# A change to a kernel

A Trainium2 kernel in raw Bass. Each change is traced through the code before it is run; then its result is given, and at the end why.

## The inputs

From the reference program:

~~~python
D_MODEL = 1024
BATCH = 1
SEQ = 256
DEPTH = 2
DEC_BATCH = 8
DEC_SEQ = 1
PAST_LEN = 2048
PAGE_SIZE = 128
N_A_LAYERS = DEPTH // 2
N_B_LAYERS = DEPTH - N_A_LAYERS
N_DENSE = (DEPTH + 1) // 2
N_MOE = DEPTH // 2
POOL_WINDOWS = (2, 4, 8, 16)
N_POOL_GROUPS = len(POOL_WINDOWS)
POOL_GROUP = D_MODEL // N_POOL_GROUPS
POOL_STATE = max(POOL_WINDOWS) - 1
ATTN_GROUPS = ((128, 1), (512, 4), (2048, 16))
N_ATTN_GROUPS = len(ATTN_GROUPS)
N_KV_HEADS = 16
HEAD_DIM = D_MODEL // N_KV_HEADS
N_Q_HEADS = N_ATTN_GROUPS * N_KV_HEADS
MAX_WINDOW = max(w for w, _ in ATTN_GROUPS)
BLK = 128
ROPE_THETA = 10000.0
D_FF = 2816
N_EXPERTS = 8
TOP_K = 2
D_FF_EXPERT = 3584
EPS = 1e-6
kernel_name = "yoco_pool_dilated_attn_step"
_drawn_inputs = setup_inputs
def setup_inputs(seed: int = 0) -> dict:
    key = jax.random.key(seed)
    ks = iter(jax.random.split(key, 48))
    D = D_MODEL
    def nrm(shape, scale=1.0):
        return scale * jax.random.normal(next(ks), shape, jnp.float32)
    def gain(shape):
        return 1.0 + 0.05 * nrm(shape)
    kv_buf = min(MAX_WINDOW, PAST_LEN)
    kv_width = N_KV_HEADS * HEAD_DIM
    return {
        "x_prompt": nrm((BATCH, SEQ, D)),
        "x_sample": nrm((DEC_BATCH, DEC_SEQ, D)),
        "state_pool": nrm((DEC_BATCH, N_A_LAYERS, POOL_STATE, D)),
        "cache_k": nrm((DEC_BATCH, kv_buf, N_KV_HEADS, HEAD_DIM)),
        "cache_v": nrm((DEC_BATCH, kv_buf, N_KV_HEADS, HEAD_DIM)),
        "c_prompt": nrm((BATCH, D)),
        "c_sample": nrm((DEC_BATCH, D)),
        "ada_mix_w": nrm((DEPTH, D, 3 * D), 0.5 * D ** -0.5),
        "ada_mix_b": nrm((DEPTH, 3 * D), 0.02),
        "g_pre_mix": gain((DEPTH, D)),
        "g_post_mix": gain((DEPTH, D)),
        "pool_w": nrm((N_A_LAYERS, N_POOL_GROUPS, POOL_GROUP, POOL_GROUP), POOL_GROUP ** -0.5),
        "pool_scale": 1.0 + 0.1 * nrm((N_A_LAYERS, D)),
        "g_kv": gain((D,)),
        "w_kv": nrm((D, 2 * kv_width), D ** -0.5),
        "w_q": nrm((N_B_LAYERS, D, N_Q_HEADS * HEAD_DIM), D ** -0.5),
        "w_o": nrm((N_B_LAYERS, kv_width, D), kv_width ** -0.5),
        "ada_ffn_w": nrm((DEPTH, D, 3 * D), 0.5 * D ** -0.5),
        "ada_ffn_b": nrm((DEPTH, 3 * D), 0.02),
        "g_pre_ffn": gain((DEPTH, D)),
        "g_post_ffn": gain((DEPTH, D)),
        "ffn_w1": nrm((N_DENSE, D, D_FF), D ** -0.5),
        "ffn_w3": nrm((N_DENSE, D, D_FF), D ** -0.5),
        "ffn_w2": nrm((N_DENSE, D_FF, D), D_FF ** -0.5),
        "router_w": nrm((N_MOE, D, N_EXPERTS), D ** -0.5),
        "router_b": nrm((N_MOE, N_EXPERTS), 0.01),
        "moe_w1": nrm((N_MOE, N_EXPERTS, D, D_FF_EXPERT), D ** -0.5),
        "moe_w3": nrm((N_MOE, N_EXPERTS, D, D_FF_EXPERT), D ** -0.5),
        "moe_w2": nrm((N_MOE, N_EXPERTS, D_FF_EXPERT, D), D_FF_EXPERT ** -0.5),
    }
def setup_inputs(seed=0):
    import zlib
    import numpy as np
    out = dict(_drawn_inputs(seed))
    spreads = {}
    factors = {'router_b': 3.006}
    for name, (base, spread) in spreads.items():
        noise = np.random.default_rng([zlib.crc32(name.encode()), seed]).standard_normal(out[name].shape)
        drawn = base * np.exp(spread * noise) if base else spread * noise
        out[name] = __import__('jax').numpy.asarray(drawn.astype(out[name].dtype))
    for name, factor in factors.items():
        out[name] = (out[name] * factor).astype(out[name].dtype)
    return out
~~~

## The kernel

This version passes the check below. Parts that the changes do not touch are left out, as marked.

~~~python
from contextlib import ExitStack
import concourse.bass as bass
from concourse import mybir
F32 = mybir.dt.float32
F32R = mybir.dt.float32r
I32 = mybir.dt.int32
ALU = mybir.AluOpType
ACT = mybir.ActivationFunctionType
X = mybir.AxisListType.X
P = 128
D = 1024
KC = D // P
T = 256
NB = 8
HALVES = (slice(0, KC // 2), slice(KC // 2, KC))
NT = T + NB
# ... lines 17 to 24 left out
NE = 8
# ... lines 26 to 28 left out
SCALE = HD ** -0.5
RING = 7
PAIRS = 3
SLAB = 2048
# ... lines 33 to 38 stand in the diff
    at = 0
    for name, n in (("cos", NT), ("sin", NT), ("mask", NG * 256), ("cnt", 4 * 16), ("ident", P), ("rot", P),
                    ("before", P), ("ones", P), ("iota", SLOTS * PASSES), ("tri", NE * NE), ("eps", 1), ("slot", 4), ("head", H)):
        CONST[name] = (at, at + n)
        at += n
    return at
NCONST = _lay()
IOTA_KEPT = CONST["iota"][0] + NE
IOTA_LEFT = CONST["iota"][1] - IOTA_KEPT
# ... lines 48 to 52 left out
def slab_plan():
    plan = []
    ada = [[("ada", s, r, 4, c, 512) for c in range(0, 3 * D, 512) for r in (0, 4)] for s in range(4)]
    plan += ada[0] + ada[1]
    for c in range(0, FF, 256):
        plan += [("w1", 0, 0, KC, c, 256), ("w3", 0, 0, KC, c, 256)]
    for c in range(0, D, 256):
        plan += [("w2", 0, r, min(8, FB - r), c, 256) for r in range(0, FB, 8)]
    plan += ada[2]
    lin = [("wq", 0, 0, KC, c, 256) for c in range(0, NG * D, 256)]
# ... lines 63 to 71 left out
def yoco_step(nc, w, o):
# ... lines 73 to 92 left out
    with ExitStack() as ctx:
# ... lines 94 to 102 left out
        def over(name, other, skip, shape, dt):
            return nc.alloc_sbuf_tensor_at(name, shape, dt, offset=placed[other] + 4 * skip)
        def sem(name):
            return ctx.enter_context(nc.semaphore(name))
        wide = [ctx.enter_context(nc.psum_tensor(f"wide{i}", [P, 1024], F32)) for i in range(4)]
        bank = [wide[i // 2][:, 512 * (i % 2):512 * (i % 2 + 1)] for i in range(8)]
        ring = sb("ring", [P, RING, SLAB])
        w_hi = sb("w_hi", [P, PAIRS, SLAB], F32R)
        w_lo = sb("w_lo", [P, PAIRS, SLAB], F32R)
        const = sb("const", [P, NCONST - IOTA_LEFT])
# ... lines 113 to 117 left out
        cos, sin, ident, rot, before, ones, iota = (cst(n) for n in ("cos", "sin", "ident", "rot", "before", "ones", "iota"))
        one1 = ones[:, 0:1]
        eps1 = cst("eps")
# ... lines 121 to 123 left out
        xT = sb("xT", [P, KC, NT])
# ... lines 125 to 127 left out
        ada = sb("ada", [P, 4, 24, 1 + NB])
# ... lines 129 to 148 left out
        def at(offset, *shape):
            n = 1
            for s in shape:
                n *= s
            assert offset + n <= PHASE, (offset, shape)
            v = phase[:, offset:offset + n]
            if len(shape) == 2:
                v = v.rearrange("p (a b) -> p a b", a=shape[0])
            if len(shape) == 3:
                v = v.rearrange("p (a b c) -> p a b c", a=shape[0], b=shape[1])
            if len(shape) == 4:
                v = v.rearrange("p (a b c d) -> p a b c d", a=shape[0], b=shape[1], c=shape[2])
            return v
# ... lines 162 to 191 left out
        hflat = hT[:, :, :].rearrange("p a b -> p (a b)")
# ... lines 193 to 210 left out
        x2tok = at(3072, 3, D)
        gtok = at(6144, 2, D)
        xe_hi = over("xe_hi", "phase", 8192, [P, KC, SLOTS], F32R)
        xe_lo = over("xe_lo", "phase", 9216, [P, KC, SLOTS], F32R)
        xg = hflat[:, 0:D]
        ye = mflat[:, 0:D]
        gsel = mflat[0:1 + NB, D:D + P]
        grow = at(10240, D)[0:1 + NB, :]
        upT_hi = [over(f"upT_hi{i}", "tT", 1024 * i, [P, 4, P], F32R) for i in range(2)]
        upT_lo = [over(f"upT_lo{i}", "tT", 1024 * i + 512, [P, 4, P], F32R) for i in range(2)]
# ... lines 221 to 226 left out
        gate = at(11360, 3, NE)
# ... lines 228 to 231 left out
        gpair = at(11464, 2, 3)
        r_a = at(11472, 3, NE, NE)
        r_b = at(11664, 3, NE, NE)
# ... lines 235 to 240 stand in the diff
        y_rows = [nc.dram_tensor(f"y_rows{i}", (n, D), F32).ap() for i, n in enumerate(ROWS)]
        slab_in = [sem(f"slab_in{i}") for i in range(RING)]
        hi_done, lo_done = sem("hi_done"), sem("lo_done")
# ... lines 244 to 251 left out
        act_step, dve_step, pool_step = sem("act_step"), sem("dve_step"), sem("pool_step")
# ... lines 253 to 278 left out
            "lg_summed", "lg_max", "lg_exp", "sel_ready", "pos_summed"))
        ht_turned, ht_taken = sem("ht_turned"), sem("ht_taken")
        x2_turned, x2_taken = sem("x2_turned"), sem("x2_taken")
        gate_turned, gate_rows, gate_spread, gate_taken = (sem(n) for n in ("gate_turned", "gate_rows", "gate_spread", "gate_taken"))
# ... lines 283 to 290 stand in the diff
        out_done, moved_up = sem("out_done"), sem("moved_up")
        k_rows, v_rows, n_rows, ps_rows = sem("k_rows"), sem("v_rows"), sem("n_rows"), sem("ps_rows")
        def slab_source(item):
            name, k, r, nr, c, ncol = item
            a = {"ada": lambda: (w["ada_mix_w"], w["ada_ffn_w"])[k % 2][k // 2], "w1": lambda: w["ffn_w1"][0],
# ... lines 296 to 302 left out
        def slab_view(n):
            name, k, r, nr, c, ncol = plan[n]
            return ring[:, n % RING, 0:nr * ncol].rearrange("p (k n) -> p k n", k=nr)
# ... lines 306 to 308 left out
        def expert_source(e, m, j, half):
            if m == 2:
                rows = slice(512 * j + 256 * half, 512 * j + 256 * (half + 1))
                return w["moe_w2"][0, bass.ds(e, 1), rows, :].rearrange("a (k p) n -> p (a k) n", p=P)
            return w[f"moe_w{m}"][0, bass.ds(e, 1), 512 * half:512 * (half + 1), 512 * j:512 * (j + 1)].rearrange("a (k p) n -> p (a k) n", p=P)
# ... lines 314 to 328 left out
        def _(sp):
            sp.dma_start(const[:, 0:IOTA_KEPT], w["shape_constants"][:, 0:IOTA_KEPT]).then_inc(in_const, 16)
            sp.dma_start(const[:, IOTA_KEPT:NCONST - IOTA_LEFT], w["shape_constants"][:, IOTA_KEPT + IOTA_LEFT:NCONST]).then_inc(in_const, 16)
# ... lines 332 to 351 left out
            for n, item in enumerate(plan):
                if n >= RING:
                    slab_free(n - RING)
                if item[0] in ("ck", "cv"):
                    rows = w["cache_k" if item[0] == "ck" else "cache_v"]
# ... lines 357 to 385 left out
            for q, n in enumerate((P, P, NB)):
                sp.wait_ge(y_done, q + 1)
                rows = o["y_sample"][:, 0, :] if q == 2 else o["y_prompt"][0, P * q:P * (q + 1), :]
                sp.dma_start(rows, fout[0:n, q, :]).then_inc(out_done, 16)
            sp.wait_ge(out_done, 16 * 5)
        @block.tensor
        def _(pe):
# ... lines 393 to 401 left out
            pe.transpose(bank[0][:, 96:176], vrow2[:, :], ident[0:80, 0:80]).then_inc(vec_turned, 1)
# ... lines 403 to 537 left out
            def spread(t):
                g = t // NB
                rows = slice(32 * g, 32 * (g + 1))
# ... lines 541 to 565 left out
            def sample_weights():
# ... lines 567 to 571 left out
                pe.matmul(bank[5][:, 0:P], pnewb, ident, start=True, stop=True).then_inc(pn_spread, 1)
# ... lines 573 to 619 left out
            late, early = slice(P, 2 * P), slice(0, P)
            even, odd = slice(0, HD), slice(HD, 2 * HD)
            def score_step(p, step):
                whole, part, b0, b1 = ((even, odd, 0, 5), (odd, even, 2, 4))[step]
# ... lines 624 to 701 left out
            for c, n in ((0, P), (1, P), (2, NB)):
                for k in range(KC):
                    pe.matmul(bank[0][0:n, NE * c:NE * (c + 1)], hT[:, k, P * c:P * c + n], rw[:, k, :], start=(k == 0), stop=False)
                mm = pe.matmul(bank[0][0:n, NE * c:NE * (c + 1)], ones[0:1, 0:n], rb[0:1, :], start=False, stop=True)
            mm.then_inc(lg_summed, 1)
            for k in range(KC):
                if k >= 2:
                    pe.wait_ge(ht_taken, k - 1)
                for c, n in ((0, P), (1, P), (2, NB)):
                    mm = pe.transpose(bank[2 + k % 2][0:n, P * c:P * (c + 1)], hT[:, k, c * P:c * P + n], ident)
                mm.then_inc(ht_turned, 1)
            pe.wait_ge(sel_ready, 1)
            rows = (P, P, NB)
            for c in range(3):
                for k in range(c + 1):
                    n = rows[k]
                    pe.matmul(bank[1][0:rows[c], NE * c:NE * (c + 1)], (before if k == c else ones)[0:n, 0:rows[c]], sel[0:n, k, :],
                              start=(k == 0), stop=(k == c))
            for k in range(3):
                mm = pe.matmul(bank[1][:, 3 * NE:4 * NE], ones[0:rows[k], :], sel[0:rows[k], k, :], start=(k == 0), stop=(k == 2))
            mm.then_inc(pos_summed, 1)
            for k in range(KC):
                if k >= 2:
                    pe.wait_ge(x2_taken, k - 1)
                for c, n in ((0, P), (1, P), (2, NB)):
                    mm = pe.transpose(bank[4 + k % 2][0:n, P * c:P * (c + 1)], xT[:, k, c * P:c * P + n], ident)
                mm.then_inc(x2_turned, 1)
            for k in range(KC):
                mm = pe.transpose(bank[6 + k // 4][0:1 + NB, P * (k % 4):P * (k % 4 + 1)], ada[:, 3, 16 + k, :], ident)
            mm.then_inc(gate_turned, 1)
            pe.wait_ge(gate_rows, 1)
            pe.wait_ge(x2_taken, KC)
            for q in range(2):
                cols = slice(512 * q, 512 * (q + 1))
# ... lines 736 to 741 stand in the diff
                pe.wait_ge(x_in, e * 16 + 16 * (c * NE + ahead + 1))
                if c and not ahead:
                    pe.wait_ge(xe_ready, c * NE)
                for k in range(KC):
                    mm = pe.transpose(bank[k // 4][:, P * (k % 4):P * (k % 4 + 1)], xg[:, P * k:P * (k + 1)], ident)
                    if k % 4 == 3:
                        mm.then_inc(xe_turned, 1)
            def expert(e, c, last):
                def weights(m, j, half, rows):
                    k = eslabs.index((m, j, half))
                    pe.wait_ge(lo_done, e * PER_E + (NSPLIT + c * NE * PER_E + k + 1))
                    return [t[:, (NSPLIT + k) % PAIRS, :].rearrange("p (k n) -> p k n", k=rows) for t in (w_hi, w_lo)]
                def count(per, k):
                    return e * per + (c * NE * per + k)
                def product(m, j, bk):
                    for half in range(2):
                        hi, lo = weights(m, j, half, 4)
                        for i in range(4):
                            k = 4 * half + i
                            mm = three(bank[bk][0:SLOTS, :], (xe_hi[:, k, :], xe_lo[:, k, :]), (hi[:, i, :], lo[:, i, :]), k == 0, k == KC - 1)
# ... lines 762 to 768 left out
                def down(j, between=None):
                    pe.wait_ge(upT_ready, count(FCH, j + 2))
                    if j == 0:
                        pe.wait_ge(y0_copied, count(1, 1))
                        pe.wait_ge(y1_copied, count(1, 1))
                    for half in range(2):
                        hi, lo = weights(2, j, half, 2)
                        for i in range(2):
                            for q in range(2):
                                cols = slice(512 * q, 512 * (q + 1))
                                mm = three(bank[6 + q][0:SLOTS, :], (upT_hi[j % 2][:, 2 * half + i, :], upT_lo[j % 2][:, 2 * half + i, :]),
# ... lines 780 to 793 left out
                if not last:
                    turn_rows(e, c, 1)
                down(FCH - 1)
            def experts(c):
                turn_rows(0, c, 0)
                with pe.Fori(0, NE - 1) as e:
# ... lines 800 to 805 stand in the diff
                    experts(c)
        @block.scalar
        def _(act):
            steps = [0]
            def link(ins):
                steps[0] += 1
                ins.then_inc(act_step, 1)
                act.wait_ge(act_step, steps[0])
            split_to = [0]
            def high(i):
# ... lines 816 to 820 left out
                act.activation(w_hi[:, i % PAIRS, 0:size], ring[:, n % RING, 0:size], ACT.Copy).then_inc(hi_done, 1)
# ... lines 822 to 825 left out
            def ada_rows(s, j):
# ... lines 827 to 829 left out
                act.activation(arow[:, j % 2, :], bank[2 + j % 2][:, :], ACT.Copy).then_inc(arow_ready, 1)
# ... lines 831 to 834 left out
            def norm(i, src):
                for hf, ks in enumerate(HALVES):
                    act.wait_ge(norm_in, 2 * i + hf + 1)
                    act.activation(tT[:, ks, :], src[:, ks, :], ACT.Square).then_inc(sq_ready, 1)
                act.wait_ge(norm_summed, i + 1)
                act.activation(std[:, :], bank[7][:, 0:NT], ACT.Sqrt, bias=eps1, scale=1.0 / D).then_inc(std_ready, 1)
            def pool_out():
                for i in range(KC):
                    act.wait_ge(pool_summed, i + 1)
                    act.activation(mT[:, i, :], bank[i % 2][:, 0:NT], ACT.Copy, scale=vec2[:, 72 + i:73 + i]).then_inc(pool_taken, 1)
# ... lines 845 to 866 left out
            def operand_high(n, out, src):
                for hf, ks in enumerate(HALVES):
                    act.wait_ge(h_ready, 2 * n - 1 + hf)
                    act.activation(out[:, ks, :], src[:, ks, :], ACT.Copy).then_inc(act_hi, 1)
            operand_high(1, tHi, hT)
            i0 = firsts[("w1", 0)]
            def g_high(c):
                for i in (2 * c, 2 * c + 1):
                    act.wait_ge(fup_done, i + 1)
                    act.activation(gHi[:, i, :], g_new[:, i % 4, :], ACT.Copy).then_inc(g_hi, 1)
# ... lines 877 to 900 left out
            def query_high(g):
                rows = slice(32 * g, 32 * (g + 1))
# ... lines 903 to 906 left out
            def pick(t):
                rows = slice(32 * (t // NB), 32 * (t // NB + 1))
# ... lines 909 to 911 left out
                act.activation(q_pick[rows, t % 2, :], ident[rows, col:col + 1].to_broadcast([32, P]), ACT.Copy).then_inc(picked, 1)
# ... lines 913 to 917 left out
            for c in range(LIN):
                act.wait_ge(pair_used, i_lin + c + 1)
                for m in range(2):
                    src = bank[2 * (c % 2) + m][:, 0:NT]
                    r = 2 * c + m
                    if c >= LIN - 4:
                        act.activation(vraw[:, r - 2 * (LIN - 4), :], src, ACT.Copy).then_inc(lin_raw, 1)
# ... lines 925 to 927 left out
                    act.activation(rawT[:, r % 4, :], src, ACT.Copy, scale=(SCALE if c < 4 * NG else 1.0)).then_inc(lin_raw, 1)
# ... lines 929 to 937 left out
                if c == LIN - 2:
                    act.wait_ge(s_turned, 1)
                    act.dma_start(const[:, MASK:MASK + NG * 256], w["shape_constants"][:, MASK:MASK + NG * 256]).then_inc(in_mask, 16)
                    act.wait_ge(s_max, 1)
                    act.activation(s_soft, s_soft, ACT.Exp, bias=s_stat[:, 0:1], accum_out=s_stat[:, 1:2]).then_inc(s_exp, 1)
# ... lines 943 to 947 left out
            act.activation(mask_r[:, :, :], mask, ACT.Copy).then_inc(mask_ready, 1)
# ... lines 949 to 962 left out
            def whole_exp(p, n):
# ... lines 964 to 966 left out
                act.activation(sm[n][:, :, 0:T], wide[n][:, 0:768].rearrange("p (g k) -> p g k", g=NG), ACT.Exp,
                               bias=p_stat[:, p % 2, 0, 2 * n:2 * n + 1], accum_out=p_stat[:, p % 2, 1, 2 * n:2 * n + 1]).then_inc(a_exp, 1)
            def early_exp(p, n):
# ... lines 970 to 972 left out
                act.activation(sm[n][:, :, T:T + P], bank[4 + n][:, 0:384].rearrange("p (g k) -> p g k", g=NG), ACT.Exp,
                               bias=p_stat[:, p % 2, 0, 2 * n + 1:2 * n + 2], accum_out=p_stat[:, p % 2, 1, 2 * n + 1:2 * n + 2]).then_inc(a_exp, 1)
            def columns_out(p, n):
# ... lines 976 to 978 left out
                act.activation(p_T[n], bank[6][:, 0:384], ACT.Copy).then_inc(a_copied, 1)
            def values_high(p):
                act.wait_ge(a_out, p + 1)
                act.activation(hLo[:, p, 0:T], bank[7][:, 0:T], ACT.Copy).then_inc(a_hi, 1)
            for p in range(KC + 2):
# ... lines 984 to 986 left out
                if p == 1:
                    act.wait_ge(sv_summed, 1)
                    act.wait_ge(n_rows, 32)
                    act.activation(hLo[:, :, T:NT], small[:, :, :], ACT.Copy).then_inc(sv_hi, 1)
# ... lines 991 to 1004 left out
            for c in range(4):
                highs(i0 + c + PAIRS)
                act.wait_ge(pair_used, i0 + c + 1)
                for m in range(2):
                    act.activation(woT[:, 2 * c + m, :], bank[((2, 3), (4, 5))[c % 2][m]][:, 0:NT], ACT.Copy).then_inc(wo_taken, 1)
            for j in range(6):
# ... lines 1011 to 1013 left out
                if j == 2:
                    norm(6, xT)
# ... lines 1016 to 1019 left out
            for k in range(KC):
                act.wait_ge(ht_turned, k + 1)
                act.activation(htok[:, 0:2, P * k:P * (k + 1)], bank[2 + k % 2][:, 0:256].rearrange("p (c n) -> p c n", c=2), ACT.Copy)
                act.activation(htok[0:NB, 2, P * k:P * (k + 1)], bank[2 + k % 2][0:NB, 256:384], ACT.Copy).then_inc(ht_taken, 1)
            for k in range(KC):
# ... lines 1025 to 1030 stand in the diff
            def high(e, c, k):
                slot, ahead = (NPRE + k) % RING, k // PER_E
                act.wait_ge(pair_used, e * PER_E + (NSPLIT + c * NE * PER_E + k - PAIRS + 1))
                act.wait_ge(slab_in[slot], e * (16 * len(use[slot])) + (
                    before_experts[slot] + 16 * ((c * NE + ahead) * len(use[slot]) + use[slot].index(k % PER_E) + 1)))
                act.activation(w_hi[:, (NSPLIT + k) % PAIRS, :], ring[:, slot, :], ACT.Copy).then_inc(hi_done, 1)
            def gathered_high(e, c, ahead):
                act.wait_ge(xe_turned, e * 2 + (2 * (c * NE + ahead) + 2))
                for q in range(2):
                    ins = act.activation(xe_hi[:, 4 * q:4 * q + 4, :], bank[q][:, :].rearrange("p (k n) -> p k n", k=4), ACT.Copy)
                ins.then_inc(xe_hi_ready, 1)
            def expert(e, c, last):
                def count(per, k):
                    return e * per + (c * NE * per + k)
                def turned_high(j):
                    act.wait_ge(up_turned, count(FCH, j + 1))
                    act.activation(upT_hi[j % 2][:, :, :], bank[5][:, :].rearrange("p (k n) -> p k n", k=4), ACT.Copy).then_inc(upT_hi_ready, 1)
                for k, (m, j, half) in enumerate(eslabs):
                    if (m, j, half) == (2, FCH - 2, 0):
                        turned_high(FCH - 1)
                    if k + PAIRS < PER_E or not last:
                        high(e, c, k + PAIRS)
                    if (m, half) == (1, 1):
                        act.wait_ge(pair_used, used_by(e, c, 1, j))
                        act.wait_ge(up_ready, count(FCH, j + 1))
                        act.activation(up_s[0:SLOTS, :], bank[3][0:SLOTS, :], ACT.Silu).then_inc(silu_done, 1)
                        if j >= 1:
                            turned_high(j - 1)
                    if (m, j, half) == (2, FCH - 2, 1):
                        if not last:
                            gathered_high(e, c, 1)
                act.wait_ge(pair_used, used_by(e, c, 2, FCH - 1))
                act.wait_ge(y_free, count(1, 1))
                act.activation(ye[0:SLOTS, 0:512], bank[6][0:SLOTS, :], ACT.Copy).then_inc(y0_copied, 1)
# ... lines 1065 to 1069 left out
                    expert(e, c, False)
                expert(NE - 1, c, True)
            experts(0)
            overflow = act.value_load(flag[0:1, 0:1], min_val=0, max_val=1)
# ... lines 1074 to 1084 stand in the diff
            steps = [0]
            def link(ins):
                steps[0] += 1
                ins.then_inc(dve_step, 1)
                dve.wait_ge(dve_step, steps[0])
# ... lines 1090 to 1095 left out
            dve.tensor_reduce(fold[:, :], ident.rearrange("p (a b) -> p b a", a=4)[:, 0:9, :], X, ALU.add).then_inc(fold_ready, 1)
            dve.tensor_reduce(cst("head"), ident.rearrange("p (a r) -> p r a", a=8), X, ALU.add)
            for f in range(2):
                dve.tensor_reduce(slot8[:, 4 * f:4 * (f + 1)], ident.rearrange("p (i f r) -> p f i r", f=2, r=16)[:, f], X, ALU.add)
# ... lines 1100 to 1104 left out
            for k in range(KC):
                dve.wait_ge(x_turned, k + 1)
                dve.tensor_copy(xT[:, k, :], bank[2 + k % 2][:, 0:NT]).then_inc(x_taken, 1)
            dve.wait_ge(x_taken, KC)
            dve.sem_inc(norm_in, 2)
# ... lines 1110 to 1116 left out
            def ada_take(s, kind, layer):
# ... lines 1118 to 1126 left out
                dve.sem_inc(ada_taken, 1)
# ... lines 1128 to 1136 left out
            def modulate(s, out, ks, done, src=None):
# ... lines 1138 to 1142 left out
                if done is not None:
                    dve.sem_inc(done, 1)
            def residual(s, ks, done):
# ... lines 1146 to 1149 left out
                if done is not None:
                    dve.sem_inc(done, 1)
# ... lines 1152 to 1174 left out
            dve.sem_inc(pm_ready, 1)
            for hf in range(2):
                dve.wait_ge(pool_taken, KC // 2 * (hf + 1))
                dve.sem_inc(norm_in, 1)
# ... lines 1179 to 1201 left out
            for c in range(FB // 2):
# ... lines 1203 to 1205 left out
                for m in range(2):
# ... lines 1207 to 1210 left out
                    dve.tensor_tensor(g_new[:, i % 4, :], bank[4 * (c % 2) + 2 + m][:, 0:NT], silu_up[:, i % 2, :], ALU.mult).then_inc(fup_done, 1)
# ... lines 1212 to 1220 left out
            for hf in range(2):
                dve.wait_ge(fdn_taken, KC // 2 * (hf + 1))
                dve.sem_inc(norm_in, 1)
# ... lines 1224 to 1236 left out
            def rope(r):
# ... lines 1238 to 1241 left out
                dve.tensor_tensor(out, out, rot_a, ALU.add).then_inc(rot_done, 1)
                dve.wait_ge(rot_done, r + 1)
            def query_low(g):
                rows = slice(32 * g, 32 * (g + 1))
# ... lines 1246 to 1250 left out
            def key_sums(t):
                dve.wait_ge(k_halved, t + 1)
                dve.tensor_reduce(s_scores[:, t // NB, H * (t % NB):H * (t % NB + 1)],
                                  k_prod[t % 2].rearrange("p (h d) -> p h d", d=HD)[:, :, 0:HD // 2], X, ALU.add).then_inc(k_summed, 1)
# ... lines 1255 to 1266 left out
            def key_input():
                dve.wait_ge(act_lo, 4)
                for ks in HALVES:
# ... lines 1270 to 1273 left out
                    dve.sem_inc(h_ready, 1)
            def own_keys():
# ... lines 1276 to 1285 left out
                dve.sem_inc(pair_ready, 1)
            def sample_softmax():
# ... lines 1288 to 1293 left out
                dve.tensor_scalar(s_soft, s_soft, s_stat[:, 2:3], None, ALU.mult).then_inc(s_prob, 1)
# ... lines 1295 to 1337 left out
            def whole_max(p, n):
                dve.tensor_reduce(p_stat[:, p % 2, 0, 2 * n:2 * n + 1], wide[n][:, 0:768], X, ALU.max, negate=True).then_inc(a_max, 1)
            def early_max(p, n):
                dve.tensor_reduce(p_stat[:, p % 2, 0, 2 * n + 1:2 * n + 2], bank[4 + n][:, 0:384], X, ALU.max, negate=True).then_inc(a_max, 1)
            def weight(p, n):
# ... lines 1343 to 1345 left out
                dve.tensor_scalar(p_sum[n][:, T:T + P], p_sum[n][:, T:T + P], p_stat[:, p % 2, 2, 2 * n + 1:2 * n + 2], None, ALU.mult).then_inc(a_norm, 1)
# ... lines 1347 to 1382 left out
            for hf in range(2):
                dve.wait_ge(wo_taken, KC // 2 * (hf + 1))
                dve.sem_inc(norm_in, 1)
# ... lines 1386 to 1400 left out
            rows = (P, P, NB)
# ... lines 1402 to 1412 left out
            dve.sem_inc(sel_ready, 1)
# ... lines 1414 to 1424 left out
            for c in range(1, PASSES):
                link(dve.tensor_tensor(r_a[:, :, 0, :], r_a[:, :, 0, :], r_a[:, :, 1 + c, :], ALU.add))
            for i in range(2):
                ins = dve.tensor_tensor(r_b[:, :, i, :], r_a[:, :, 0, :], picks[:, i], ALU.mult)
            link(ins)
            for i in range(2):
                ins = dve.tensor_reduce(rowsum[:, i, :], r_b[:, :, i, :], X, ALU.add)
            link(ins)
            dve.tensor_copy(row[:, 0], rowsum).then_inc(row_ready, 1)
            link(dve.tensor_scalar(r_d, rowsum, ROWS[0] - 0.5, 4.0 * (ROWS[0] + ROWS[1]), ALU.is_lt, ALU.mult))
            link(dve.tensor_tensor(r_d, r_d, rowsum, ALU.add))
            dve.tensor_scalar(row[:, 1], r_d, -float(ROWS[0]), None, ALU.add).then_inc(row_ready, 1)
            dve.wait_ge(lg_exp, 1)
            link(dve.tensor_tensor(r_c, r_c, sel, ALU.mult))
            link(dve.tensor_reduce(r_s[:, :, 1:2], r_c, X, ALU.add))
            link(dve.reciprocal(r_s[:, :, 2:3], r_s[:, :, 1:2]))
            link(dve.tensor_tensor(gate, r_c, r_s[:, :, 2:3].to_broadcast([P, 3, NE]), ALU.mult))
            for i in range(2):
                ins = dve.tensor_tensor(r_b[:, :, i, :], gate, picks[:, i], ALU.mult)
            link(ins)
            for i in range(2):
                ins = dve.tensor_reduce(gpair[:, i, :], r_b[:, :, i, :], X, ALU.add)
            link(ins)
# ... lines 1448 to 1453 stand in the diff
            ins.then_inc(gate_rows, 1)
            dve.wait_ge(gate_spread, 1)
            for q in range(2):
                cols = slice(512 * q, 512 * (q + 1))
                dve.tensor_copy(gtok[:, 0, cols], bank[4 + q][:, :])
                ins = dve.tensor_copy(gtok[0:NB, 1, cols], bank[6 + q][0:NB, :])
            ins.then_inc(gate_taken, 1)
            dve.sem_inc(moe_ready, 1)
            dve.sem_inc(up_ready, 1)
            dve.sem_inc(y1_copied, 1)
            dve.sem_inc(upT_ready, 1)
            def low(e, c, k):
                i, slot = (NSPLIT + k) % PAIRS, (NPRE + k) % RING
                dve.wait_ge(hi_done, e * PER_E + (NSPLIT + c * NE * PER_E + k + 1))
                dve.tensor_tensor(w_lo[:, i, :], ring[:, slot, :], w_hi[:, i, :].bitcast(F32), ALU.subtract).then_inc(lo_done, 1)
            def gathered_low(e, c, ahead):
                dve.wait_ge(xe_hi_ready, e + (c * NE + ahead + 1))
                for q in range(2):
# ... lines 1472 to 1477 stand in the diff
                def turned_low(j):
                    dve.wait_ge(upT_hi_ready, count(FCH, j + 1))
# ... lines 1480 to 1485 stand in the diff
                        dve.tensor_tensor(up[0:SLOTS, :], bank[4][0:SLOTS, :], up_s[0:SLOTS, :], ALU.mult).then_inc(up_ready, 1)
                    if (m, j, half) == (2, FCH - 2, 0):
                        turned_low(FCH - 1)
                    if k + PAIRS < PER_E or not last:
# ... lines 1490 to 1492 left out
                    if (m, j, half) == (2, FCH - 2, 1) and not last:
                        gathered_low(e, c, 1)
                dve.wait_ge(pair_used, used_by(e, c, 2, FCH - 1))
                dve.wait_ge(y_free, count(1, 1))
                dve.tensor_copy(ye[0:SLOTS, 512:1024], bank[7][0:SLOTS, :]).then_inc(y1_copied, 1)
            def experts(c):
                for k in range(PAIRS):
                    low(0, c, k)
                gathered_low(0, c, 0)
                with dve.Fori(0, NE - 1) as e:
# ... lines 1503 to 1522 stand in the diff
            pool.dma_start(o["pool_sample"][:, 0, 0:STATE - 1, :], w["state_pool"][:, 0, 1:STATE, :]).then_inc(moved_up, 16)
            pool.wait_ge(moved_up, 16)
            def turned_half(r):
                out = qT[:, r, :] if r < NG * KC else kT[:, r - NG * KC, :]
                pool.wait_ge(lin_raw, r + 1)
                pool.tensor_tensor(out, rawT[:, r % 4, :], cos, ALU.mult).then_inc(cos_done, 1)
            def halve(t):
                pool.wait_ge(k_used, t + 1)
                x = k_prod[t % 2].rearrange("p (h d) -> p h d", d=HD)
                pool.tensor_tensor(x[:, :, 0:HD // 2], x[:, :, 0:HD // 2], x[:, :, HD // 2:HD], ALU.add).then_inc(k_halved, 1)
# ... lines 1533 to 1538 left out
            for p in range(KC):
                for n in range(2):
# ... lines 1541 to 1543 left out
                    pool.tensor_tensor(p_sum[n], sm[n][:, 0, :], sm[n][:, 1, :], ALU.add).then_inc(pool_step, 1)
                    pool.wait_ge(pool_step, 2 * p + n + 1)
                    pool.tensor_tensor(p_sum[n], p_sum[n], sm[n][:, 2, :], ALU.add).then_inc(a_sum, 1)
            pool.sem_inc(y_free, 1)
            pool.wait_ge(wo_taken, KC)
            pool.memset(ye[:, :], 0.0).then_inc(zero_ready, 1)
            pool.wait_ge(zero_ready, 1)
            def slab_rows(table, e, c):
                at = SLOTS * (e + NE * max(c - 1, 0))
                return table[min(c, 1)][at:at + SLOTS, :]
            def clear(c):
                for e in range(NE):
                    pool.dma_start(slab_rows(x_rows, e, c), ye[:, :]).then_inc(cleared, 16)
            def scatter(over):
                for q, n in enumerate(rows):
# ... lines 1559 to 1570 stand in the diff
            pool.wait_ge(ht_taken, KC)
            pool.wait_ge(row_ready, 1)
            scatter(0)
# ... lines 1574 to 1576 left out
            def experts(c):
                for e in range(NE):
                    done = c * NE + e
                    if e == 0:
                        if c:
                            pool.wait_ge(xe_turned, 2 * done)
                        rows_in(0, c)
# ... lines 1584 to 1593 stand in the diff
            with pool.If(overflow > 0):
                pool.memset(ye[:, :], 0.0).then_inc(zero_ready, 1)
                pool.wait_ge(zero_ready, 2)
                for c in range(1, PASSES):
                    clear(c)
                pool.wait_ge(cleared, 16 * NE * PASSES)
                pool.wait_ge(row_ready, 2)
                scatter(1)
# ... lines 1602 to 1610 stand in the diff
    def put(name, v):
        a, b = CONST[name]
        t[:, a:b] = np.asarray(v, np.float32).reshape(-1, b - a)
# ... lines 1614 to 1624 left out
    put("ident", np.eye(P))
# ... lines 1626 to 1629 left out
    put("before", p[:, None] < p[None, :])
    put("ones", np.ones((P, P)))
    put("iota", np.tile(np.arange(SLOTS * PASSES), (P, 1)))
# ... lines 1633 to 1659 left out
~~~

## The check

Each version is built for the chip and then run in the instruction-level simulator with its race detector on. The run must end, and the outputs must be finite and agree with the reference within bounds. A version can fail by a data race, a semaphore race, a deadlock, NaN or inf, wrong values, a read of memory that it has not written, or a refusal by the build. The simulator fills memory that was never written with NaN and refuses most reads of bytes that still belong to an earlier tile.

## Change 1, to the kernel above

~~~diff
--- before.py
+++ after.py
@@ -33,6 +33,7 @@
 SLOTS = 128
 PASSES = -(-NT // SLOTS)
 ROWS = (NE * SLOTS, (PASSES - 1) * NE * SLOTS)
+EARLY_ROWS = (NE - 1) * SLOTS
 NEG = -1e30
 CONST = {}
 def _lay():
@@ -235,6 +236,11 @@
         row = over("row", "phase", 11864, [P, 2, 2, 3], I32)
         tail_s = at(11880, 3, 4)
         r_d = at(11896, 2, 3)
+        pickT = over("pickT", "ada", 0, [P, NT], F32)[:, :]
+        pick = at(11906, 3, P)
+        xflat = xT[:, :, :].rearrange("p a b -> p (a b)")
+        part = [xflat[:, 0:D], xflat[:, D:2 * D], over("part_s", "const", 0, [P, D], F32)[:, :]]
+        early = [hflat[:, 0:D], hflat[:, D:2 * D]]
         back = ring[:, 0:3, :].rearrange("p a (b n) -> p (a b) n", n=D)
         fout = ring[:, 3:6, 0:D]
         x_rows = [nc.dram_tensor(f"x_rows{i}", (n, D), F32).ap() for i, n in enumerate(ROWS)]
@@ -283,8 +289,9 @@
         row_ready, scattered, x_in, xe_turned = sem("row_ready"), sem("scattered"), sem("x_in"), sem("xe_turned")
         zero_ready, cleared = sem("zero_ready"), sem("cleared")
         y_stored, y_free, f_ready, f_std, y_done = (sem(n) for n in ("y_stored", "y_free", "f_ready", "f_std", "y_done"))
-        y_over = sem("y_over")
-        y_back = [sem(f"y_back{q}") for q in range(3)]
+        y_over, over_added = sem("y_over"), sem("over_added")
+        count_row, pick_ready, pick_turned, pick_taken = (sem(n) for n in ("count_row", "pick_ready", "pick_turned", "pick_taken"))
+        early_zero, early_in, early_done, merged = (sem(n) for n in ("early_zero", "early_in", "early_done", "merged"))
         moe_ready, flag_ready = sem("moe_ready"), sem("flag_ready")
         silu_done, up_ready, up_turned = (sem(n) for n in ("silu_done", "up_ready", "up_turned"))
         y0_copied, y1_copied = sem("y0_copied"), sem("y1_copied")
@@ -736,6 +743,12 @@
                 pe.matmul(bank[4 + q][:, :], gsel[:, :], grow[:, cols], start=True, stop=True)
                 mm = pe.matmul(bank[6 + q][0:NB, :], ident[0:1 + NB, 1:1 + NB], grow[:, cols], start=True, stop=True)
             mm.then_inc(gate_spread, 1)
+            pe.wait_ge(ht_taken, KC)
+            pe.matmul(bank[2][:, 0:P], ones, before, start=True, stop=True).then_inc(count_row, 1)
+            pe.wait_ge(pick_ready, 1)
+            for q, n in enumerate(rows):
+                mm = pe.transpose(bank[2][:, P * (q + 1):P * (q + 1) + n], pick[0:n, q, :], ident[0:n, 0:n])
+            mm.then_inc(pick_turned, 1)
             pe.wait_ge(gate_taken, 1)
             pe.wait_ge(moe_ready, 1)
             def turn_rows(e, c, ahead):
@@ -800,6 +813,13 @@
                     expert(e, c, False)
                 expert(NE - 1, c, True)
             experts(0)
+            pe.wait_ge(pick_taken, 1)
+            pe.wait_ge(y0_copied, NE + 1)
+            pe.wait_ge(y1_copied, NE + 1)
+            for q, n in enumerate(rows):
+                for h in range(2):
+                    mm = pe.matmul(wide[q][0:n, 512 * h:512 * (h + 1)], pickT[:, P * q:P * q + n], ye[:, 512 * h:512 * (h + 1)], start=True, stop=True)
+                mm.then_inc(merged, 1)
             overflow = pe.value_load(flag[0:1, 0:1], min_val=0, max_val=1)
             with pe.If(overflow > 0):
                 for c in range(1, PASSES):
@@ -1025,6 +1045,8 @@
                 act.wait_ge(x2_turned, k + 1)
                 act.activation(x2tok[:, 0:2, P * k:P * (k + 1)], bank[4 + k % 2][:, 0:256].rearrange("p (c n) -> p c n", c=2), ACT.Copy)
                 act.activation(x2tok[0:NB, 2, P * k:P * (k + 1)], bank[4 + k % 2][0:NB, 256:384], ACT.Copy).then_inc(x2_taken, 1)
+            act.wait_ge(pick_turned, 1)
+            act.activation(pickT, bank[2][:, P:P + NT], ACT.Copy).then_inc(pick_taken, 1)
             act.sem_inc(silu_done, 1)
             act.sem_inc(y0_copied, 1)
             use = [[k for k in range(PER_E) if (NPRE + k) % RING == r] for r in range(RING)]
@@ -1074,11 +1096,11 @@
             with act.If(overflow > 0):
                 for c in range(1, PASSES):
                     experts(c)
+                act.wait_ge(over_added, 2)
+            act.activation(tail_s[:, 0, 3:4], eps1, ACT.Sqrt)
             for q, n in enumerate((P, P, NB)):
                 act.wait_ge(f_ready, q + 1)
-                act.activation(back[0:n, q, :], fout[0:n, q, :], ACT.Square, accum_out=tail_s[0:n, q, 0:1]).then_inc(act_step, 1)
-            for q, n in enumerate((P, P, NB)):
-                act.wait_ge(act_step, steps[0] + q + 1)
+                link(act.activation(back[0:n, q, :], part[q][0:n, :], ACT.Square, accum_out=tail_s[0:n, q, 0:1]))
                 act.activation(tail_s[0:n, q, 1:2], tail_s[0:n, q, 0:1], ACT.Sqrt, bias=eps1[0:n], scale=1.0 / D).then_inc(f_std, 1)
         @block.vector
         def _(dve):
@@ -1448,6 +1470,10 @@
             link(dve.tensor_reduce(r_s[:, 0, 3:4], bank[1][:, 3 * NE:4 * NE], X, ALU.max))
             dve.tensor_scalar(flag[:, :], r_s[:, 0, 3:4], SLOTS + 0.5, None, ALU.is_gt).then_inc(flag_ready, 1)
             dve.wait_ge(flag_ready, 1)
+            dve.wait_ge(count_row, 1)
+            for q, n in enumerate(rows):
+                ins = dve.tensor_scalar(pick[0:n, q, :], bank[2][0:n, 0:P], r_a[0:n, q, 1, NE - 1:NE], gate[0:n, q, NE - 1:NE], ALU.is_equal, ALU.mult)
+            ins.then_inc(pick_ready, 1)
             dve.wait_ge(gate_turned, 1)
             for q in range(2):
                 ins = dve.tensor_copy(grow[:, 512 * q:512 * (q + 1)], bank[6 + q][0:1 + NB, :])
@@ -1472,6 +1498,12 @@
                     ins = dve.tensor_tensor(xe_lo[:, 4 * q:4 * q + 4, :], bank[q][:, :].rearrange("p (k n) -> p k n", k=4),
                                             xe_hi[:, 4 * q:4 * q + 4, :].bitcast(F32), ALU.subtract)
                 ins.then_inc(xe_ready, 1)
+            def early_sum(q):
+                n = rows[q]
+                dve.wait_ge(early_in, 32 * (q + 1))
+                link(dve.tensor_scalar(early[0][0:n, :], early[0][0:n, :], gpair[0:n, 0, q:q + 1], None, ALU.mult))
+                dve.scalar_tensor_tensor(part[q][0:n, :], early[1][0:n, :], gpair[0:n, 1, q:q + 1], early[0][0:n, :], ALU.mult, ALU.add)\
+                   .then_inc(early_done, 1)
             def expert(e, c, last):
                 def count(per, k):
                     return e * per + (c * NE * per + k)
@@ -1480,6 +1512,8 @@
                     dve.tensor_tensor(upT_lo[j % 2][:, :, :], bank[5][:, :].rearrange("p (k n) -> p k n", k=4),
                                       upT_hi[j % 2][:, :, :].bitcast(F32), ALU.subtract).then_inc(upT_ready, 1)
                 for k, (m, j, half) in enumerate(eslabs):
+                    if last and c == 0 and k in (14, 20, 26):
+                        early_sum((k - 14) // 6)
                     if (m, half) == (3, 1):
                         dve.wait_ge(pair_used, used_by(e, c, 3, j))
                         dve.wait_ge(silu_done, count(FCH, j + 2))
@@ -1503,20 +1537,26 @@
                     expert(e, c, False)
                 expert(NE - 1, c, True)
             experts(0)
+            tiles = tuple(enumerate((P, P, NB)))
+            dve.wait_ge(early_done, 3)
+            for q, n in tiles:
+                dve.wait_ge(merged, q + 1)
+                dve.tensor_tensor(part[q][0:n, :], part[q][0:n, :], wide[q][0:n, :], ALU.add).then_inc(f_ready, 1)
             overflow = dve.value_load(flag[0:1, 0:1], min_val=0, max_val=1)
             with dve.If(overflow > 0):
                 for c in range(1, PASSES):
                     experts(c)
-            tiles = tuple(enumerate((P, P, NB)))
-            for q, n in tiles:
-                dve.wait_ge(y_back[q], 32)
-                link(dve.tensor_scalar(back[0:n, q, :], back[0:n, q, :], gpair[0:n, 0, q:q + 1], None, ALU.mult))
-                dve.scalar_tensor_tensor(fout[0:n, q, :], back[0:n, 3 + q, :], gpair[0:n, 1, q:q + 1], back[0:n, q, :], ALU.mult, ALU.add)\
-                   .then_inc(f_ready, 1)
+                dve.wait_ge(f_ready, 3)
+                dve.wait_ge(y_over, 16 * 6)
+                for i in range(2):
+                    for q, n in tiles:
+                        ins = dve.scalar_tensor_tensor(part[q][0:n, :], back[0:n, 3 * i + q, :], gpair[0:n, i, q:q + 1], part[q][0:n, :], ALU.mult, ALU.add)
+                    ins.then_inc(over_added, 1)
+                    dve.wait_ge(over_added, i + 1)
             for q, n in tiles:
                 dve.wait_ge(f_std, q + 1)
                 link(dve.reciprocal(tail_s[0:n, q, 2:3], tail_s[0:n, q, 1:2]))
-                link(dve.scalar_tensor_tensor(fout[0:n, q, :], fout[0:n, q, :], tail_s[0:n, q, 2:3], gtok[0:n, q // 2, :], ALU.mult, ALU.mult))
+                link(dve.scalar_tensor_tensor(fout[0:n, q, :], part[q][0:n, :], tail_s[0:n, q, 2:3], gtok[0:n, q // 2, :], ALU.mult, ALU.mult))
                 dve.tensor_tensor(fout[0:n, q, :], fout[0:n, q, :], x2tok[0:n, q, :], ALU.add).then_inc(y_done, 1)
         @block.gpsimd
         def _(pool):
@@ -1559,12 +1599,26 @@
                     for i in range(2):
                         pool.indirect_dma_start(x_rows[over][:, :], bass.IndirectOffsetOnAxis(ap=row[0:n, over, i, q:q + 1], axis=0),
                                                 htok[0:n, q, :], None, bounds_check=ROWS[over] - 1, oob_is_err=False).then_inc(scattered, 16)
-            def collect(over, done):
+            def collect_early():
+                for q, n in enumerate(rows):
+                    if q:
+                        pool.wait_ge(early_done, q)
+                    pool.memset(hflat[0:n, 0:2 * D], 0.0).then_inc(early_zero, 1)
+                    pool.wait_ge(early_zero, q + 1)
+                    for i in range(2):
+                        pool.indirect_dma_start(early[i][0:n, :], None, y_rows[0][:, :],
+                                                bass.IndirectOffsetOnAxis(ap=row[0:n, 0, i, q:q + 1], axis=0),
+                                                bounds_check=EARLY_ROWS - 1, oob_is_err=False).then_inc(early_in, 16)
+                pool.wait_ge(early_done, 3)
+            def collect_over():
+                pool.memset(ring[:, 0:3, :], 0.0).then_inc(zero_ready, 1)
+                pool.wait_ge(zero_ready, 3)
                 for q, n in enumerate(rows):
                     for i in range(2):
-                        pool.indirect_dma_start(back[0:n, 3 * i + q, :], None, y_rows[over][:, :],
-                                                bass.IndirectOffsetOnAxis(ap=row[0:n, over, i, q:q + 1], axis=0),
-                                                bounds_check=ROWS[over] - 1, oob_is_err=False).then_inc(done[q], 16)
+                        pool.indirect_dma_start(back[0:n, 3 * i + q, :], None, y_rows[1][:, :],
+                                                bass.IndirectOffsetOnAxis(ap=row[0:n, 1, i, q:q + 1], axis=0),
+                                                bounds_check=ROWS[1] - 1, oob_is_err=False).then_inc(y_over, 16)
+                pool.wait_ge(y_over, 16 * 6)
             rows = (P, P, NB)
             clear(0)
             pool.wait_ge(cleared, 16 * NE)
@@ -1584,10 +1638,16 @@
                     if e + 1 < NE:
                         pool.wait_ge(xe_turned, 2 * (done + 1))
                         rows_in(e + 1, c)
+                    if done == NE - 1:
+                        pool.wait_ge(xe_turned, 2 * NE)
+                        collect_early()
+                        pool.wait_ge(merged, 3)
+                        pool.sem_inc(y_free, 1)
+                        continue
                     pool.wait_ge(y0_copied, done + 2)
                     pool.wait_ge(y1_copied, done + 2)
                     pool.dma_start(slab_rows(y_rows, e, c), ye[:, :]).then_inc(y_stored, 16)
-                    pool.wait_ge(y_stored, 16 * (done + 1))
+                    pool.wait_ge(y_stored, 16 * (done + 1 - min(c, 1)))
                     pool.sem_inc(y_free, 1)
             experts(0)
             overflow = pool.value_load(flag[0:1, 0:1], min_val=0, max_val=1)
@@ -1602,9 +1662,7 @@
                 pool.wait_ge(scattered, 16 * 12)
                 for c in range(1, PASSES):
                     experts(c)
-                collect(1, [y_over] * 3)
-                pool.wait_ge(y_over, 16 * 6)
-            collect(0, y_back)
+                collect_over()
 def shape_constants():
     import numpy as np
     t = np.zeros((P, NCONST), np.float32)
~~~

### Trace

1. Diff, in order.
   - `EARLY_ROWS` = 7·128 = 896.
   - New views: `pickT` over `ada`, `pick` at 11906, `part` over `xT` and `const`, `early` over `hflat`.
   - New semaphores: `over_added`, `count_row`, `pick_*`, `early_*`, `merged`. `y_back` goes.
   - PE: after `gate_spread`, a counting matmul into bank 2, then three transposes of `pick`.
   - PE: after `experts(0)`, merge matmuls into `wide[0..2]`.
   - ACT: copies bank 2 to `pickT`; the tail squares `part`.
   - DVE: builds `pick` just after `flag_ready`.
   - DVE: `early_sum` inside the last expert, then a merge add and a new overflow add.
   - Pool: `collect_early`, `collect_over`, no store for expert 7, and a shifted `y_stored` count.

2. Views. `pickT` takes floats 0..263 of `ada`, which has 4·24·9 = 864. The gate transposes read `ada[:, 3, 16 + k, :]`, from float 648+144 = 792 on, so nothing needed there is hit. `part_s` takes `const` floats 0..1023. With cos 0..263, sin 264..527 and mask 528..1295, `ident` starts at 1360 and `ones`, `before` and `eps` lie beyond, untouched. `xflat` and `hflat` hold 8·264 = 2112 floats, enough for 2048. `pick` ends at 11906+384 = 12290 against `PHASE`, whose value is left out; nothing can be charged there.

3. Does the counting matmul produce what `pick` needs? `pe.matmul(bank[2][:, 0:P], ones, before, ...)` sums `before[p, j]` over p, giving j = 0..127 in every row. `is_equal` against a position, then `mult` by the gate, is zero for unselected tokens. The lines that fill `r_a[..., 1, :]` are left out. Operands are one PSUM tensor and two fp32 `[n,1]` scalars. The Trainium skill allows VectorE one PSUM tensor input, pointer scalars not counted, so the instruction is legal.

4. In what order do PE and DVE meet around that matmul? PE's program, as printed:
   - `mm.then_inc(gate_turned, 1)` after eight transposes of `ada`;
   - `pe.wait_ge(gate_rows, 1)`;
   - `pe.wait_ge(x2_taken, KC)`;
   - the q loop, ending `mm.then_inc(gate_spread, 1)`;
   - added: `pe.wait_ge(ht_taken, KC)` and the matmul with `.then_inc(count_row, 1)`.

   So `count_row` becomes 1 only after PE has passed `gate_rows >= 1`.

   DVE's program, as printed:
   - `dve.wait_ge(flag_ready, 1)`;
   - added: `dve.wait_ge(count_row, 1)`;
   - three `tensor_scalar` into `pick`, the last with `pick_ready`;
   - `dve.wait_ge(gate_turned, 1)`;
   - the two `tensor_copy` into `grow`, then `ins.then_inc(gate_rows, 1)`.

   So `gate_rows` becomes 1 only after DVE has passed `count_row >= 1`.

5. Run with values. PE reaches `gate_rows` after posting `gate_turned` = 1, and `gate_rows` is 0. DVE has posted `sel_ready`, and PE's position sums let it run on to `flag_ready` = 1; it then stands at `count_row`, which is 0. Could another line raise either? `count_row` is a new name whose only printed increment is PE's added matmul. `gate_rows` has one printed increment, DVE's after the `grow` copies. Could the engine start a later instruction past the blocked wait? PE may pull an LDWEIGHTS ahead, but the Trainium skill's TensorE page says MATMULs stay in program order, and the counting matmul sits behind the sequencer's own wait. Before the change DVE went from `flag_ready` straight to `gate_turned`, already 1, so no cycle existed. Here there is one: PE needs `gate_rows`, DVE needs `count_row`, and each is behind the other's wait, on every schedule and every input.

6. The rest, briefly. Would bank 2 be safe if reached? `ht_taken` = 8 covers ACT's reads of it; `count_row`, `pick_ready`, `pick_turned` and `pick_taken` chain PE, DVE, PE, ACT, PE. The transposes end at column 128+264 = 392, inside 512.

7. Merge: `y0_copied` and `y1_copied` at NE+1 = 9 (one seed plus eight experts) cover `ye` and the last reads of banks 3 to 5. Pool's `y_free`: seed 1, seven stores make 8, and expert 7 waits `count(1, 1)` = 8; closed. `y_stored`: at done = 6 it waits 112; at c = 1, done = 8 it waits 16·8 = 128, which is seven stores plus one.

8. `collect_early`: `xe_turned` 16 frees `hflat`, and the memset completes by `early_zero` before each pair of gathers. Rows up to 895 come from stored experts 0..6; larger ones are skipped and leave zeros. `early_in` climbs 32 per q, and Pool's next memset waits on `early_done`.

9. Overflow branch: PE's `turn_rows(0, 1, 0)` writes banks 0 and 1, while DVE's read of `wide[0]` signals only `f_ready`, which no printed PE line waits on. That is a possible conflict only when an expert has more than 128 tokens, and it lies after the point of step 5.

10. Weighing: the two-engine cycle of steps 4 and 5 is certain and comes before any expert runs. The bank conflict of step 9 is conditional and later. The forecast is that PE stops at `gate_rows` and DVE at `count_row`, other engines pile up behind them, and the run never ends.

Verdict before the run: it deadlocks (chance of passing: 2 in 100).

### Result

The version deadlocked.

~~~text
DeadlockException: Deadlock detected!
simulate(): machine quiescent with 15 timeline(s) still parked — deadlock:
  Core 0: PE waits for DVE, DVE waits for PE.
  The program has branches, so an instruction said to be still to come may never run.
  Core 0: PE is stuck at I-5532 (EventSemaphore, just before kernel.py:743): gate_rows (Sem210) is 0 and must be >= 1. DVE I-13125 (TensorCopy, kernel.py:1479)
~~~

## Trying a fix

Steps 4 and 5 found this. PE's stop at kernel.py:743, gate_rows (Sem210) 0 against 1, is their first half; DVE's pending I-13125 TensorCopy at line 1479 lies behind count_row. The counting matmul needs only ht_taken, so it can precede PE's gate_rows wait.

~~~diff
--- before.py
+++ after.py
@@ -737,4 +737,6 @@
                 mm = pe.transpose(bank[6 + k // 4][0:1 + NB, P * (k % 4):P * (k % 4 + 1)], ada[:, 3, 16 + k, :], ident)
             mm.then_inc(gate_turned, 1)
+            pe.wait_ge(ht_taken, KC)
+            pe.matmul(bank[2][:, 0:P], ones, before, start=True, stop=True).then_inc(count_row, 1)
             pe.wait_ge(gate_rows, 1)
             pe.wait_ge(x2_taken, KC)
@@ -744,6 +746,4 @@
                 mm = pe.matmul(bank[6 + q][0:NB, :], ident[0:1 + NB, 1:1 + NB], grow[:, cols], start=True, stop=True)
             mm.then_inc(gate_spread, 1)
-            pe.wait_ge(ht_taken, KC)
-            pe.matmul(bank[2][:, 0:P], ones, before, start=True, stop=True).then_inc(count_row, 1)
             pe.wait_ge(pick_ready, 1)
             for q, n in enumerate(rows):
~~~

ACT reaches ht_taken = 8 without either stuck semaphore, so PE posts count_row before it waits for gate_rows, and DVE can build pick and then grow. Bank 2 stays untouched until pick_ready, and every count is unchanged. What remains is what the deadlock hid: the unseen meaning of r_a row 1, and step 9's conflict between PE's transposes and DVE's read of wide[0], which matters only if the overflow branch runs. Chance of passing: 80 in 100.

The patched version passed the check.

The run confirms that moving the `ht_taken` wait and the counting matmul ahead of `gate_rows` lets both engines finish; the patched version was not run on a chip. It cures the cycle and gives up neither an overlap nor any part of the change. Moving DVE's `count_row` wait and `pick` lines after the `gate_rows` increment should serve too. The pass does not show whether the overflow branch ran, so step 9's conflict stays open.

## Why change 1 failed

The deciding rule comes from the code: each of two in-order instruction streams waits for an increment that the other issues only after its own wait. Before the change DVE went from `flag_ready` straight to `gate_turned`, which PE posts before its `gate_rows` wait, so no cycle could form.

A chip would hang too: the overview page of the Trainium skill says that the engines have their own streams and meet only through semaphores.

The trace in hindsight. Steps 4 and 5 decided it, and both hold: the two programs were listed in order and both semaphores were followed to 0.

Steps 2 and 3 rested on left-out lines for the value of `PHASE` and for the filling of `r_a`; the passing version settles under the check that the views fit and that the values agree. Step 8 relied on `EARLY_ROWS - 1` to skip the rows of expert 7, although the gather names the whole of `y_rows[0]` as its source. The patched version keeps those lines and passes.

The conflict of step 9, between `turn_rows` in banks 0 and 1 and DVE's read of `wide[0]`, stands in the patched version as well. No result shows the overflow branch being taken with more than 128 tokens for one expert, so that doubt stays open (not run).

To carry over. When a change adds a handshake between two engines that already exchange semaphores, write both instruction streams side by side and check that each new increment stands before any wait whose own increment lies behind the new wait on the other engine.
